# A change to a kernel

A Trainium2 kernel in Tile. Each change is traced through the code before it is run; then its result is given, and at the end why.

## The inputs

From the reference program:

~~~python
D_MODEL = 1024
BATCH = 1
SEQ = 512
DEPTH = 1
N_HEADS = 8
HEAD_DIM = 64
ATTN_WIDTH = N_HEADS * HEAD_DIM
MOBA_BLOCK = 256
MOBA_TOPK = 3
Q_BLOCK = 128
POOL_WINDOWS = (2, 4, 8, 16)
N_POOL_GROUPS = 4
POOL_WIDTH = D_MODEL // 2
POOL_GROUP = POOL_WIDTH // N_POOL_GROUPS
N_BUCKETS = 32
MAX_DISTANCE = 128
D_FF = 2816
CONV_WIDTH = 3
N_BRANCHES = 2
ALPHA = (2.0 * DEPTH) ** 0.25
BETA = (8.0 * DEPTH) ** -0.25
LN_EPS = 1e-5
IN_COLS = 3 * ATTN_WIDTH + POOL_WIDTH + N_BRANCHES * D_MODEL
NEG = -1e30
kernel_name = "hybrid_moba_pool_gated_deepnorm"
_drawn_inputs = setup_inputs
def setup_inputs(seed: int = 0) -> dict:
    key = jax.random.key(seed)
    ks = jax.random.split(key, 20)
    f32 = jnp.float32
    nrm = lambda k, shape, s: jax.random.normal(k, shape, f32) * s
    x = jax.random.normal(ks[0], (BATCH, SEQ, D_MODEL), f32)
    w_in = nrm(ks[1], (DEPTH, D_MODEL, IN_COLS), D_MODEL ** -0.5)
    col_scale = jnp.ones((IN_COLS,), f32).at[2 * ATTN_WIDTH:3 * ATTN_WIDTH].set(BETA)
    w_in = w_in * col_scale
    rel_bias = nrm(ks[2], (N_HEADS, N_BUCKETS), 0.5)
    w_pool_group = nrm(ks[3], (DEPTH, N_POOL_GROUPS, POOL_GROUP, POOL_GROUP), POOL_GROUP ** -0.5)
    pool_scale = 1.0 + nrm(ks[4], (DEPTH, POOL_WIDTH), 0.02)
    w_branch_attn = nrm(ks[5], (DEPTH, ATTN_WIDTH, D_MODEL), ATTN_WIDTH ** -0.5 * BETA)
    w_branch_pool = nrm(ks[6], (DEPTH, POOL_WIDTH, D_MODEL), POOL_WIDTH ** -0.5 * BETA)
    w_out = nrm(ks[7], (DEPTH, D_MODEL, D_MODEL), D_MODEL ** -0.5 * BETA)
    ln1_g = 1.0 + nrm(ks[8], (DEPTH, D_MODEL), 0.02)
    ln1_b = nrm(ks[9], (DEPTH, D_MODEL), 0.02)
    w_ffn_in = nrm(ks[10], (DEPTH, D_MODEL, 2 * D_FF), D_MODEL ** -0.5)
    conv_w = nrm(ks[11], (DEPTH, CONV_WIDTH, D_FF), CONV_WIDTH ** -0.5)
    conv_b = nrm(ks[12], (DEPTH, D_FF), 0.01)
    w_ffn_out = nrm(ks[13], (DEPTH, D_FF, D_MODEL), D_FF ** -0.5 * BETA)
    ln2_g = 1.0 + nrm(ks[14], (DEPTH, D_MODEL), 0.02)
    ln2_b = nrm(ks[15], (DEPTH, D_MODEL), 0.02)
    return {"x": x, "w_in": w_in, "rel_bias": rel_bias, "w_pool_group": w_pool_group,
            "pool_scale": pool_scale, "w_branch_attn": w_branch_attn, "w_branch_pool": w_branch_pool,
            "w_out": w_out, "ln1_g": ln1_g, "ln1_b": ln1_b, "w_ffn_in": w_ffn_in,
            "conv_w": conv_w, "conv_b": conv_b, "w_ffn_out": w_ffn_out,
            "ln2_g": ln2_g, "ln2_b": ln2_b}
def setup_inputs(seed=0):
    import zlib
    import numpy as np
    out = dict(_drawn_inputs(seed))
    spreads = {}
    factors = {'rel_bias': 8.0,
     'pool_scale': 25.232,
     'w_branch_attn': 3.195,
     'ln1_g': 2.857,
     'ln1_b': 2.706,
     'conv_b': 22.808,
     'ln2_g': 8.253,
     'ln2_b': 8.231}
    for name, (base, spread) in spreads.items():
        noise = np.random.default_rng([zlib.crc32(name.encode()), seed]).standard_normal(out[name].shape)
        drawn = base * np.exp(spread * noise) if base else spread * noise
        out[name] = __import__('jax').numpy.asarray(drawn.astype(out[name].dtype))
    for name, factor in factors.items():
        out[name] = (out[name] * factor).astype(out[name].dtype)
    return out
~~~

## The kernel

This version passes the check below. Parts that the changes do not touch are left out, as marked.

~~~python
import math
from contextlib import ExitStack
import concourse.bass as bass
import concourse.tile as tile
from concourse import mybir
from concourse._compat import with_exitstack
F32 = mybir.dt.float32
F32R = mybir.dt.float32r
AF = mybir.ActivationFunctionType
ALU = mybir.AluOpType
PSUM = bass.MemoryType.PSUM
P = 128
S = 512
D = 1024
KT = D // P
NT = S // P
H = 8
DH = 64
DFF = 2816
NF = DFF // P
POOL_WINDOWS = (2, 4, 8, 16)
N_BUCKETS = 32
MAX_DISTANCE = 128
ALPHA = 2.0 ** 0.25
EPS = 1e-5
NEG = -1e30
STRIP = 640
PAD = 16
LEAD = 3
RING = 5
SLOT = D + 64
BESIDE = 2
TMP = 7
PLAIN = (3, 2)
WARM = 7
RAW = 1
KH = NF // 2
TAIL = 8
GSEVEN = 1
BRANCH = (("z", 0), ("z", 1), ("z", 2), ("br", 6), ("o", 0), ("o", 1), ("o", 2), ("br", 7))
SEVEN = tuple(range(2, 19))
COVER = 4
AHEAD = {"A": 4, "X": 5, "D": 6}
EARLY = {("i", 1, "X"): 3, ("i", 1, "D"): 2, ("i", 2, "A"): 3, ("i", 2, "X"): 2, ("i", 2, "D"): 3}
SUMMED = (("i", 1),)
PRODUCTS = ("T3", "B11", "B21", "T1", "T2", "B22", "T4")
@with_exitstack
def layer_kernel(ctx: ExitStack, tc: tile.TileContext, xT, x, w_v, w_c, rel_bias, invcnt, w_group,
                 pscale, w_br, w_out, lnr, w_fi, convp, w_fo, out):
    nc = tc.nc
    const = ctx.enter_context(tc.tile_pool(name="const", bufs=1))
    wp = ctx.enter_context(tc.tile_pool(name="wp", bufs=1))
    edge = ctx.enter_context(tc.tile_pool(name="edge", bufs=1, side="right"))
    edge.tile([P, 8], F32, name="edge_t")
    actp = ExitStack()
    act = actp.enter_context(tc.tile_pool(name="act", bufs=1, side="right"))
    ps = ctx.enter_context(tc.tile_pool(name="ps", bufs=8, space=PSUM))
    dram = ctx.enter_context(tc.tile_pool(name="dram", bufs=1, space=bass.MemoryType.DRAM))
    def bank(name):
        return ps.tile([P, S], F32, tag="ps", name=name)
    def flip(v):
        (pst, pn), (_, n) = v.ap
        return bass.AP(tensor=v.tensor, offset=v.offset + P - 1, ap=[[pst, pn], [P, n // P], [-1, P]])
    def split(hi, lo, src, copy=None):
        if copy:
            copy(hi, src)
        else:
            state["hi"] = nc.scalar.activation(hi, src, AF.Copy)
        state["lo"] = nc.vector.tensor_tensor(lo, src, hi.bitcast(F32), op=ALU.subtract)
        return state["lo"]
# ... lines 71 to 73 left out
    at = {}
    pair_of = {}
    def add(key, *tiles):
        at[key] = len(chunks)
        chunks.extend(tiles)
    def add_seven(key, *two):
        pair_of[key] = two
        for q in "AXDY":
            add((*key, q), (key, q))
# ... lines 83 to 88 left out
    for n, j in fill:
        add((n, j), w_c[first[n] + j])
    for n, key in enumerate(BRANCH[:-1]):
        add(key, w_br[n])
    for f in range(GSEVEN, KT):
# ... lines 94 to 107 left out
    def slot(i, n, near=False):
        o = BESIDE if near else 0
        return tuple(wp.tile([P, SLOT], F32R, tag=f"w{q}", name=f"w{q}{i}", bufs=RING)[:, o:o + n]
                     for q in ("hi", "lo"))
    state = {"next": 0, "limit": WO0 - 1}
    def fetch(pool=None, early=None):
        i = state["next"]
        state["next"] = i + 1
        for q, ahead in AHEAD.items():
            while coming[q]:
# ... lines 118 to 122 left out
                with ExitStack() as held:
                    if (n, f, q) == ("i", 1, "X"):
                        held.enter_context(tc.issue_after(state["neg"].ins))
                    if (n, f, q) in (("i", 1, "D"), ("i", 2, "A"), ("i", 2, "X"), ("i", 2, "D")):
                        held.enter_context(tc.issue_after(state["plain"].ins))
                    if (n, f, q) == ("i", 2, "X"):
                        held.enter_context(tc.issue_after(state["sum"].ins))
# ... lines 130 to 135 left out
        raw = wp.tile([P, D], F32, tag="wraw", name=f"wraw{i}", bufs=3)
        if pool is None:
            hi, lo = slot(i, D, FI0 <= i < FI0 + COVER)
        else:
            hi = pool.tile([P, D], F32R, name=f"whi{i}")
            lo = pool.tile([P, D], F32R, name=f"wlo{i}")
        parts = 2 if early else 1
        for c in range(parts):
            sl = slice(c * (D // parts), (c + 1) * (D // parts))
            (nc.scalar if early else nc.sync).dma_start(raw[:, sl], chunks[i][:, sl])
            split(hi[:, sl], lo[:, sl], raw[:, sl])
# ... lines 147 to 153 left out
    def araw(f):
        return wp.tile([P, D], F32, tag="wraw", name=f"araw{f}", bufs=3)
    homes = {(n, "A"): araw for n in "igf"}
    def fetch_raw(key, q):
# ... lines 158 to 165 left out
        elif key in SUMMED:
            state["plain"] = nc.sync.dma_start(r[:, :S], u[:, :S])
        else:
            v = r.rearrange("p (a c) -> p a c", a=2)
            (pst, pn), (est, _) = u.ap
            state["plain"] = nc.sync.dma_start(
                v, bass.AP(tensor=u.tensor, offset=u.offset, ap=[[pst, pn], [0, 2], [est, S]]))
            state["acc"] = nc.gpsimd.dma_start(
                v, bass.AP(tensor=a.tensor, offset=a.offset, ap=[[pst, pn], [u.offset + S - a.offset, 2], [est, S]]),
                accum_op=ALU.add)
    def fetch_seven(i, key, q):
        n = S if q == "D" else D
        raw = raws[key, "A" if q == "Y" else q]
        if q == "X" and key in SUMMED:
            with tc.issue_after(state["Y"].ins):
                for c, o in ((slice(S, D), raws[key, "D"]), (slice(0, S), raws[key, "A"][:, :S])):
                    nc.vector.tensor_tensor(raw[:, c], raw[:, :S], o, op=ALU.add)
        if q == "Y":
            with ExitStack() as held:
                if key == ("f", COVER // 2):
                    held.enter_context(tc.issue_after(state["h"].ins))
                for c, o in ((slice(0, S), raws[key, "X"][:, S:]), (slice(S, D), raw[:, :S])):
                    nc.vector.tensor_tensor(raw[:, c], o, raw[:, c], op=ALU.add)
        hi, lo = slot(i, n, True)
# ... lines 190 to 194 left out
        return hi, lo
    def half(name, sl):
        return w_fo[int(name[1]) - 1, 2 - int(name[2])][:, sl]
    def piece(c):
        return slice(c * D, min((c + 1) * D, KH * S))
    def fetch_fo(i, name, c):
        sl = piece(c)
        n = sl.stop - sl.start
        step = {"T3": "=B11", "B11": "+B12", "T1": "+B22", "T2": "+B21", "T4": None}
        if name in step:
            raw = tw[:, sl]
        else:
            raw = wp.tile([P, D], F32, tag="wraw", name=f"wraw{i}", bufs=3)[:, :n]
            nc.sync.dma_start(raw, half(name, sl))
        hi, lo = slot(i, n)
        split(hi, lo, raw)
        then = step.get(name)
        if then and then[0] == "+":
            nc.gpsimd.dma_start(raw, half(then[1:], sl), accum_op=ALU.add)
        elif then:
            nc.sync.dma_start(raw, half(then[1:], sl))
        return hi, lo
    def weights(i):
        while state["next"] <= min(i + LEAD, state["limit"]):
            fetch()
        return ready[i]
    def mm3(out_, w, a, start, stop, pin=False, **kw):
        (wh, wl), (ah, al) = w, a
        ins = nc.tensor.matmul(out_, wh, ah, start=start, stop=False, **kw)
        if pin:
            tc.keep_in_program_order(ins)
        nc.tensor.matmul(out_, wh, al, start=False, stop=False, **kw)
        state["mm"] = nc.tensor.matmul(out_, wl, ah, start=False, stop=stop, **kw)
    def split3(v, a):
        return tuple(t.rearrange("p (a c) -> p a c", a=a) for t in v)
    t1, t2 = slice(0, 256), slice(256, 512)
    k1, k2 = slice(0, 4), slice(4, 8)
    parts = ("nT1", "T3", "nT2", "T4")
    def flush():
        if pending:
            pending.pop()()
    def t_form(n, tt, b11, b12, b21, b22, cut=True, c=slice(0, 256)):
        if n in ("nT1", "T3"):
            v, a = {"nT1": (b11, b11), "T3": (b12, b22)}[n]
            nc.vector.tensor_tensor(v, a, b12, op=ALU.subtract)
        else:
            v, a = {"nT2": (b22, b11), "T4": (b21, b22)}[n]
            nc.vector.scalar_tensor_tensor(v, a, -1.0, v, op0=ALU.mult, op1=ALU.subtract)
        if cut:
            split(*(t[:, :, c] for t in tt[n]), v)
        return v
    def s_mm(key, q, part, act_, b, start, pin=False):
        wh, wl = split3(weights(at[(*key, q)]), 4 if q == "D" else KT)
        for k in range(4):
            mm3(b, (wh[:, 4 * part + k, :], wl[:, 4 * part + k, :]), (act_[0][:, k, :], act_[1][:, k, :]),
                start and k == 0, k == 3, pin and k == 0, skip_group_check=not start)
    def seven_a(key, whole, y):
        ba, bc = (bank(f"s{q}{key[0]}{key[1]}") for q in "ac")
        s_mm(key, "A", 0, (whole[0][:, k1, t1], whole[1][:, k1, t1]), ba[:, 256:], True)
        nc.scalar.activation(y, ba[:, 256:], AF.Copy)
        s_mm(key, "A", 1, (whole[0][:, k2, t1], whole[1][:, k2, t1]), bc[:, :256], True)
        return ba, bc
    def seven(key, whole, tt, y, u, done, between=None, begun=None):
        ba, bc = begun or seven_a(key, whole, y)
        bb = bank(f"sb{key[0]}{key[1]}")
        chain, low, c11 = ba[:, 256:], bb[:, :256], bc[:, :256]
        def b_(k, t):
            return whole[0][:, k, t], whole[1][:, k, t]
        flush()
        s_mm(key, "X", 0, tt["T3"], low, True)
        state["low"] = nc.scalar.activation(u[:, t2], low, AF.Copy)
        s_mm(key, "Y", 0, tt["nT2"], chain, False)
        nc.scalar.activation(u[:, t1], chain, AF.Copy)
        s_mm(key, "D", 0, tt["T4"], low, False)
        nc.vector.tensor_tensor(u[:, t1], u[:, t1], low, op=ALU.add)
# ... lines 270 to 274 left out
        def close():
            s_mm(key, "Y", 1, b_(k2, t2), chain, False, between)
            done(ba, u)
        pending.append(close)
    xT_hi = act.tile([P, KT, S], F32R, tag="actT_hi", name="xT_hi")
    xT_lo = act.tile([P, KT, S], F32R, tag="actT_lo", name="xT_lo")
    keepp = ExitStack()
    keepz = keepp.enter_context(tc.tile_pool(name="keepz", bufs=1, reuse_waits="tile"))
    zT = keepz.tile([P, 4, S], F32, tag="zT", name="zT")
    quad = ExitStack()
    gq = quad.enter_context(tc.tile_pool(name="gq", bufs=1, side="right", reuse_waits="tile"))
    qraw = [gq.tile([P, D], F32, name=f"quad{n}") for n in range(4)]
    quads = [t.rearrange("p (k t) -> p k t", k=4) for t in qraw]
    gX, gD = gq.tile([P, D], F32, name="gX"), gq.tile([P, S], F32, name="gD")
    attn = ExitStack()
    av = attn.enter_context(tc.tile_pool(name="av", bufs=3, side="right", reuse_waits="tile"))
    strips = {}
    pooling = ExitStack()
    pb = pooling.enter_context(tc.tile_pool(name="pb", bufs=1, side="right", reuse_waits="tile"))
    wg = pb.tile([P, 4, P], F32, name="wg")
    phase = ExitStack()
    pw = phase.enter_context(tc.tile_pool(name="pw", bufs=1, reuse_waits="tile"))
    ti = {n: tuple(pw.tile([P, 4, 256], F32R, name=f"i{n}_{q}") for q in ("hi", "lo")) for n in parts}
    xr = [pw.tile([P, 4, S], F32, name=f"xr{n}") for n in range(2)]
    eps_t = const.tile([P, 1], F32, name="eps_t")
    nc.gpsimd.memset(eps_t, EPS)
    dummy = const.tile([P, 1], F32, name="dummy")
    nc.scalar.activation(dummy, eps_t, AF.Copy)
    wb_ = bank("warm_ps")
    for i in range(WARM):
        nc.tensor.matmul(wb_, *(nc.const_aps.tensor(1.0, [P, n], mybir.dt.bfloat16) for n in (P, S)),
                         start=True, stop=True)
    def load_x(kt, xk, c=slice(0, S), copy=None):
        state["x"] = nc.sync.dma_start(xk[:, c], xT[kt * P:(kt + 1) * P, c])
        state["xlo"] = split(xT_hi[:, kt, c], xT_lo[:, kt, c], xk[:, c], copy)
    for kt in range(KT):
        xk = xr[kt // 4][:, kt % 4, :]
        if kt == 0:
            load_x(kt, xk, slice(0, 256), nc.vector.tensor_copy)
            fetch(early=lambda: load_x(kt, xk, slice(256, 512), nc.vector.tensor_copy))
        else:
            load_x(kt, xk)
# ... lines 317 to 320 left out
    rel = const.tile([H, N_BUCKETS], F32, name="rel")
    nc.sync.dma_start(rel, rel_bias)
    cinv = const.tile([P, PAD], F32, name="cinv")
    nc.sync.dma_start(cinv, bass.AP(tensor=invcnt.tensor, offset=invcnt.offset, ap=[[0, P], [1, PAD]]))
    psc = const.tile([P, 4], F32, name="psc")
    nc.sync.dma_start(psc, pscale)
    cvp = const.tile([P, NF, 4], F32, name="cvp")
    nc.sync.dma_start(cvp, convp)
    ident = const.tile([P, P], F32, name="ident")
    nc.gpsimd.memset(ident, 1.0)
    nc.gpsimd.affine_select(ident, ident, pattern=[[-1, P]], base=0, channel_multiplier=1,
                            compare_op=ALU.is_equal, fill=0.0)
    nc.sync.dma_start(wg, w_group)
    behind.close()
    F_d = dram.tile([H, STRIP], F32, name="F_d")
    def load_strip(h):
        strips[h] = av.tile([P, S], F32, tag="strip", name=f"strip{h}", bufs=4)
        nc.gpsimd.dma_start(strips[h], bass.AP(tensor=F_d.tensor, offset=F_d.offset + h * STRIP,
                                               ap=[[1, P], [1, S]]))
    def make_table():
        F_sb = av.tile([P, S], F32, tag="strip", name="F_sb", bufs=4)
        (pst, pn), _ = rel.ap
        runs, lo_ = _bucket_runs(), 0
        while runs:
            b, n = runs.pop(0)
            step = 0
            if n == 1:
                while runs and runs[0] == [b + n, 1]:
                    step, n = -1, n + 1
                    runs.pop(0)
            at_ = rel.offset + b - step * (n - 1)
            nc.vector.tensor_copy(F_sb[:H, S - lo_ - n:S - lo_],
                                  bass.AP(tensor=rel.tensor, offset=at_, ap=[[pst, pn], [step, n]]))
            lo_ += n
        return F_sb
    def write_table(F_sb):
        nc.gpsimd.dma_start(F_d[:, :S], F_sb[:H, :])
    def write_end():
        neg = av.tile([P, S], F32, tag="strip", name="neg", bufs=4)
        nc.vector.memset(neg[:H, :STRIP - S], NEG)
        state["neg"] = nc.sync.dma_start(F_d[:, S:], neg[:H, :STRIP - S])
    state["limit"] = 3
    vv = av.tile([P, NT, H * DH], F32, name="vv", bufs=1)
    bs = [bank(f"v{j}") for j in range(NT)]
    for kt in range(KT):
        wh, wl = split3(weights(kt // 2), 2)
        wh, wl = wh[:, kt % 2, :], wl[:, kt % 2, :]
        xs_ = [(xT_hi[:, kt, j * P:(j + 1) * P], xT_lo[:, kt, j * P:(j + 1) * P]) for j in range(NT)]
        last = kt == KT - 1
        if last:
            for j in range(NT):
                mm3(bs[j], xs_[j], (wh, wl), False, True)
                nc.scalar.activation(vv[:, j, :], bs[j], AF.Copy)
        else:
            whole = RAW if kt == 0 else 0
            for j in range(whole):
                ins = nc.tensor.matmul(bs[j], xr[0][:, 0, j * P:(j + 1) * P], state["w0"], start=True, stop=False)
                tc.keep_in_program_order(ins)
            for n, (a, b) in enumerate(((0, 0), (1, 0), (0, 1))):
                for j in range(whole, NT):
                    ins = nc.tensor.matmul(bs[j], xs_[j][a], (wh, wl)[b], start=kt == 0 and n == 0, stop=False)
                    if kt == 0:
                        tc.keep_in_program_order(ins)
    gslot = {}
    dif = {}
    QK = {}
    def split_heads(p, *behind):
        qh, ql, kh, kl = QK[p] = [av.tile([P, S], F32R, tag=t, name=f"{t}_{p}", bufs=1)
                                  for t in ("qh", "ql", "kh", "kl")]
        with ExitStack() as held:
            for ins in behind:
                held.enter_context(tc.issue_after(ins.ins))
            for hi, lo, raw, scale in ((kh, kl, raw_k[p], -1.0), (flip(qh), flip(ql), raw_q[p], DH ** -0.5)):
                nc.scalar.activation(hi, raw, AF.Copy, scale=scale)
                nc.vector.scalar_tensor_tensor(lo, raw, scale, hi.bitcast(F32), op0=ALU.mult, op1=ALU.subtract)
    sums = {}
    def pool_sum(j, b, sign=1.0, eng=None):
        eng = eng or nc.gpsimd
        w = POOL_WINDOWS[j]
        pt = pb.tile([P, PAD + S], F32, tag="tmp", name=f"pt{j}", bufs=TMP)
        nc.gpsimd.memset(pt[:, :PAD], 0.0)
        state["pt"] = nc.scalar.activation(pt[:, PAD:], b, AF.Copy, scale=sign)
        cur, sh = pt, 1
        while sh < w:
            nxt = pb.tile([P, PAD + S], F32, tag="tmp", name=f"pw{j}_{sh}", bufs=TMP)
# ... lines 406 to 408 left out
        sums[j] = pt, cur
    def pool_dif(j, *behind):
        w = POOL_WINDOWS[j]
        pt, cur = sums.pop(j)
        with ExitStack() as held:
            for ins in behind:
                held.enter_context(tc.issue_after(ins.ins))
            d, x_ = cur[:, PAD:], pt[:, PAD:]
            nc.vector.tensor_tensor(d[:, :w - 1], d[:, :w - 1], cinv[:, :w - 1], op=ALU.mult)
            nc.vector.scalar_tensor_tensor(d[:, w - 1:], d[:, w - 1:], 1.0 / w, x_[:, w - 1:], op0=ALU.mult,
                                           op1=ALU.subtract)
            nc.vector.tensor_tensor(d[:, :w - 1], d[:, :w - 1], x_[:, :w - 1], op=ALU.subtract)
            dif[j] = d
    def pool_out(j):
        b = bank(f"zb{j}")
        nc.tensor.matmul(b, wg[:, j, :], dif[j], start=True, stop=True)
        nc.scalar.activation(zT[:, j, :], b, AF.Copy, scale=psc[:, j:j + 1])
    def in_tile(kind, j):
        wh, wl = split3(weights(at[kind, j]), KT)
        b = bank(f"{kind}{j}")
        for kt in range(KT):
            mm3(b, (wh[:, kt, :], wl[:, kt, :]), (xT_hi[:, kt, :], xT_lo[:, kt, :]), kt == 0, kt == KT - 1)
        if kind == "p":
            return b
        else:
            gslot[j] = gates[:, len(gslot), :]
            nc.scalar.activation(gslot[j], b, AF.Copy)
    blocks = [xr[k][:, :, t] for k in range(2) for t in (t1, t2)]
    with tc.issue_after(state["xlo"].ins):
        formed = [t_form(parts[0], ti, *blocks, cut=False)]
    formed += [t_form(n, ti, *blocks, cut=False) for n in parts[1:3]]
    for n in range(2):
        split(*ti[parts[n]], formed[n])
    state["limit"] = at["i", 0, "A"]
    with tc.issue_after(state["lo"].ins), tc.issue_after(state["hi"].ins):
        fetch()
    formed.append(t_form(parts[3], ti, *blocks, cut=False))
    for n in range(2, 4):
        split(*ti[parts[n]], formed[n])
# ... lines 448 to 462 left out
    def heads_done(p, ba):
        raw_q[p] = qraw[p][:, :S]
        state["copy"] = nc.scalar.activation(raw_q[p], ba, AF.Copy)
    Ps = {}
    nms = {}
    exps = {}
    PTs = {}
    copies = {}
    offs = [0, P, 3 * P, 6 * P]
    def scores(p, between=None):
        two = (2 * p, 2 * p + 1)
        dst = {}
        for h in two:
            if h + 2 < H:
                load_strip(h + 2)
            b01 = bank(f"sc{h}_01")
            dst[h] = [b01[:, :2 * P], b01[:, 2 * P:], bank(f"sc{h}_2")[:, :3 * P], bank(f"sc{h}_3")]
        qh, ql, kh, kl = QK[p]
        for i in range(NT):
            if between and i == NT - 1:
                between()
            n = max(2, i + 1) * P
            q = slice(i * P, (i + 1) * P)
            for m, (a, b) in enumerate(((ql, kh), (qh, kl), (qh, kh))):
                for e, h in enumerate(two):
                    own = slice(e * DH, (e + 1) * DH)
                    with ExitStack() as held:
                        if between and not (e or m or i):
                            held.enter_context(tc.issue_after(state["mm"].ins))
                        ins = nc.tensor.matmul(dst[h][i], a[own, q], b[own, :n], start=m == 0, stop=m == 2)
                    if e or m or i:
                        tc.keep_in_program_order(ins)
        for h in two:
            maxima(h, dst[h], state["add"] if between else None)
    def maxima(h, dst, behind):
        pp = aw.tile([P, 10 * P], F32, tag="pp", name=f"pp{h}")
        nm = aw.tile([P, NT], F32, tag="nm", name=f"nm{h}")
        rs = aw.tile([P, NT], F32, tag="rs", name=f"rs{h}")
        for i in range(NT):
            n = (i + 1) * P
            with ExitStack() as held:
                if behind and i == 2:
                    held.enter_context(tc.issue_after(behind.ins))
                nc.vector.tensor_tensor_reduce(out=pp[:, offs[i]:offs[i] + n], in0=dst[i][:, :n],
                                               in1=strips[h][:, S - n:], scale=1.0, scalar=-3.0e38,
                                               op0=ALU.add, op1=ALU.max, accum_out=nm[:, i:i + 1])
        nms[h] = nc.vector.tensor_scalar(nm, nm, -1.0, None, op0=ALU.mult)
        Ps[h] = pp, nm, rs
    def softmax(h):
        pp, nm, rs = Ps[h]
        for i in range(NT):
            n = (i + 1) * P
            exps[h] = nc.scalar.activation(pp[:, offs[i]:offs[i] + n], pp[:, offs[i]:offs[i] + n], AF.Exp,
                                           bias=nm[:, i:i + 1], accum_out=rs[:, i:i + 1])
    def normalize(h):
        pp, nm, rs = Ps[h]
        with ExitStack() as held:
            if h > 1:
                held.enter_context(tc.issue_after(copies[(h & ~1) - 2][1].ins))
            nc.vector.reciprocal(rs, rs)
        for i in range(NT):
            n = (i + 1) * P
            state["norm"] = nc.gpsimd.tensor_scalar(pp[:, offs[i]:offs[i] + n], pp[:, offs[i]:offs[i] + n], rs[:, i:i + 1], 1.0,
                                    op0=ALU.mult, op1=ALU.mult)
    begun = {}
    def own(n):
        return xr[1][:, 2, n % 2 * 256:n % 2 * 256 + 256]
    def begin(n):
        begun[n] = seven_a(("i", n), (xT_hi, xT_lo), own(n))
        flush()
    for n in range(1 + pairs):
        if n == 0:
            u, done = xr[1][:, 3, :], lambda ba, u: pool_sum(0, ba)
        else:
            u = raw_k[n - 1] = qraw[n - 1][:, S:]
            done = lambda ba, u, p=n - 1: heads_done(p, ba)
        seven(("i", n), (xT_hi, xT_lo), ti, own(n), u, done, begun=begun.get(n))
        if n == 0:
            behind_sum.close()
            pool_dif(PLAIN[0], state["Y"])
            pool_sum(PLAIN[1], second)
            with tc.issue_after(state["acc"].ins):
                write_table(table)
        elif n == 1:
            pool_out(PLAIN[0])
            pool_dif(PLAIN[1], state["add"])
            pool_dif(0, state["add"])
            pool_sum(1, xr[1][:, 3, :], -1.0)
            add1 = state["add"]
        elif n == 2:
            pool_out(PLAIN[1])
            pool_dif(1, add1)
            with tc.issue_after(state["acc"].ins):
                load_strip(0)
                load_strip(1)
            split_heads(0, state["add"], state["copy"])
        elif n == 3:
            pool_out(0)
            pool_out(1)
            pooling.close()
            aw = attn.enter_context(tc.tile_pool(name="aw", bufs=4, side="right", reuse_waits="tile"))
            scores(0, lambda: begin(pairs))
            split_heads(1)
    phase.close()
    keep = keepp.enter_context(tc.tile_pool(name="keep", bufs=1, reuse_waits="tile"))
    gates = keep.tile([P, H, S], F32, name="gates")
    oT_lo = keep.tile([P, 4, S], F32R, name="oT_lo")
    zT_hi = keep.tile([P, 4, S], F32R, name="zT_hi")
    zT_lo = keep.tile([P, 4, S], F32R, name="zT_lo")
    ap = attn.enter_context(tc.tile_pool(name="ap", bufs=2, reuse_waits="tile"))
    toff = {0: 0, 1: S, 3: S + 3 * P, 2: 2 * S}
    def trans(h):
        pp = Ps[h][0]
        PT = ap.tile([P, 10 * P], F32, tag="PT", name=f"PT{h}")
        bk = [bank(f"tr{h}_{n}") for n in range(3)]
        for kb in (0, 1, 3, 2):
            o = toff[kb]
            for i in range(kb, NT):
                c = o + (i - kb) * P
                nc.tensor.transpose(bk[c // S][:, c % S:c % S + P], pp[:, offs[i] + kb * P:offs[i] + (kb + 1) * P],
                                    ident)
        one = nc.scalar.activation(PT[:, :S], flip(bk[0]), AF.Copy)
        with ExitStack() as held:
            if h + 2 < H:
                held.enter_context(tc.issue_after(nms[h + 2].ins))
            nc.vector.tensor_copy(PT[:, S:2 * S], flip(bk[1]))
            copies[h] = one, nc.vector.tensor_copy(PT[:, 2 * S:], flip(bk[2][:, :2 * P]))
        PTs[h] = PT
    def pv(p, behind=False):
        b = bank(f"ob{p}")
        late_first = (2, 3, 1, 0)
        for kb in late_first:
            n = (NT - kb) * P
            for e in (1, 0):
                h = 2 * p + e
                state["pv"] = nc.tensor.matmul(b[e * DH:(e + 1) * DH, kb * P:], vv[:, kb, h * DH:(h + 1) * DH],
                                 PTs[h][:, toff[kb]:toff[kb] + n], start=kb == late_first[0],
                                 stop=kb == late_first[-1], skip_group_check=True)
                if behind:
                    tc.keep_in_program_order(state["pv"])
        split(oT_hi[:, p, :], oT_lo[:, p, :], b)
        state["o"] = state["hi"], state["lo"]
    branch = {}
    def br_mm(f, br, b=None, ks=range(4), pin=False):
        key, o = (("br", f), 4 * br) if f >= 6 else (("oz"[br], f // 2), f % 2 * 4)
        wh, wl = split3(weights(at[key]), KT)
        b = b or bank(f"br{f}_{br}")
        for k in ks:
            src = (zT_hi[:, k, :], zT_lo[:, k, :]) if br else (oT_hi[:, k, :], oT_lo[:, k, :])
            mm3(b, (wh[:, o + k, :], wl[:, o + k, :]), src, k == 0, k == 3, pin and k == ks[0])
        return b
    def early_fetch(h, limit):
        state["limit"] = limit
        n = min(h + 3 - h % 2, H - 1)
        with ExitStack() as held:
            for ins in (nms[n], exps[n], *copies.get(h, copies.get(h - 1, ()))):
                held.enter_context(tc.issue_after(ins.ins))
            weights(limit)
    def early_branch(f):
        t = branch[f, 1] = gates[:, 2 * GSEVEN + f, :]
        nc.vector.tensor_copy(t, br_mm(f, 1))
    with tc.issue_after(state["low"].ins):
        softmax(0)
    normalize(0)
    with tc.issue_after(exps[0].ins):
        flush()
    softmax(1)
    normalize(1)
    for h in range(H):
        pair, late = divmod(h, 2)
        if not late and h + 2 < H:
            scores(pair + 1)
            if h:
                pv(pair - 1, True)
            if h + 4 < H:
                split_heads(pair + 2, nms[h + 3])
            for n in range(2):
                softmax(h + 2 + n)
        if fill:
            state["limit"] = at["z", 0]
            in_tile(*fill.pop(0))
        elif h < H - 1:
            early_fetch(h, at["z", 0] + h // 2)
            early_branch(h - 2 * GSEVEN)
        with ExitStack() as held:
            if h and not late:
                if h + 2 >= H:
                    pv(pair - 1)
                held.enter_context(tc.issue_after(state["pv"].ins))
            trans(h)
        if not late and h + 2 < H:
            for n in range(2):
                normalize(h + 2 + n)
        if h in (3, 5):
            i = h // 2 - 1
            tc.keep_in_program_order(nc.sync.dma_start(
                out[i * P:(i + 1) * P, :], bass.AP(tensor=lnr.tensor, offset=lnr.offset + 3 * D, ap=[[0, P], [1, D]])))
        if h == 0:
            with tc.issue_after(nms[2].ins), tc.issue_after(exps[0].ins):
                for k in range(4):
                    split(zT_hi[:, k, :], zT_lo[:, k, :], zT[:, k, :])
            oT_hi = keepz.tile([P, 4, S], F32R, tag="zT", name="oT_hi")
        if h == 5:
            with tc.issue_after(state["norm"].ins):
                for n, (k, t) in enumerate(((k1, t1), (k1, t2), (k2, t1), (k2, t2))):
                    nc.gpsimd.dma_start(quads[n], xT[k.start * P:k.stop * P, t].rearrange("(k p) t -> p k t", p=P))
                homes["g", "X"], homes["g", "D"] = lambda f: gX, lambda f: gD
# ... lines 670 to 680 left out
    bp = bra.enter_context(tc.tile_pool(name="bp", bufs=1, reuse_waits="tile"))
    more = bp.tile([P, 7, S], F32, name="more")
    product = bp.tile([P, S], F32, name="product")
    second = bp.tile([P, D], F32, name="second")
# ... lines 685 to 688 left out
    gx = quad.enter_context(tc.tile_pool(name="gx", bufs=1, reuse_waits="tile"))
    tg = {"nT1": tuple(gx.tile([P, 4, 256], F32R, name=f"gnT1_{q}") for q in ("hi", "lo"))}
    gx.tile([P, 256], F32, name="gx_gap")
    for n in parts[1:]:
        tg[n] = tuple(gx.tile([P, 4, 256], F32R, name=f"g{n}_{q}") for q in ("hi", "lo"))
    state["limit"] = at["o", 2]
    with tc.issue_after(copies[H - 1][0].ins), tc.issue_after(copies[H - 1][1].ins):
        weights(state["limit"])
    state["limit"] = WO0 - 1
    mts = {}
    def merged(f, a, b):
        nc.gpsimd.tensor_tensor(a, b, a, op=ALU.add)
        mts[f] = a
    unused = [more[:, n, :] for n in range(7)]
    forms = list(parts)
    order = [(6, 1), (6, 0)] + [(f, 0) for f in range(6)]
    for n, (f, br) in enumerate(order):
        if f < GSEVEN:
            with tc.issue_after(state["o"][0].ins):
# ... lines 708 to 713 left out
        else:
            t = branch[f, br] = unused.pop(0)
            nc.scalar.activation(t, b, AF.Copy)
        if n and forms:
            with tc.issue_after(state["o"][1].ins):
# ... lines 719 to 726 left out
    def gate_done(f, ba, u):
        if f < KT - 1:
            for br, v, scale in ((0, ba, 1.0), (1, u, -1.0)):
                nc.scalar.activation(v, v, AF.Sigmoid, scale=scale)
                nc.vector.tensor_tensor(branch[f, br], branch[f, br], v, op=ALU.mult)
            merged(f, branch[f, 0], branch[f, 1])
            unused.append(branch[f, 1])
        else:
            for br, v, scale in ((0, ba, 1.0), (1, u, -1.0)):
                gslot[8 * br + f] = unused.pop(0)
                nc.scalar.activation(gslot[8 * br + f], v, AF.Sigmoid, scale=scale)
    last_bank = []
    def first_half():
        last_bank.append(br_mm(KT - 1, 1, None, range(2), True))
    for f in range(GSEVEN, KT):
        if f == KT - 1:
            state["limit"] = WO0 + RING - 1
        own = slice(f % 2 * 256, f % 2 * 256 + 256)
        seven(("g", f), (xT_hi, xT_lo), tg, product[:, own], qraw[0][:, f % 2 * S:(f % 2 + 1) * S],
              lambda ba, u, f=f: gate_done(f, ba, u), first_half if f == KT - 1 else None)
    bz = br_mm(f, 1, last_bank[0], range(2, 4), True)
    flush()
    quad.close()
    ext = actp.enter_context(tc.tile_pool(name="ext", bufs=1, side="right"))
    mx_hi = act.tile([P, KT, S], F32R, tag="actT_hi", name="mx_hi")
    mx_lo = act.tile([P, KT, S], F32R, tag="actT_lo", name="mx_lo")
# ... lines 753 to 760 left out
    hw = ctx.enter_context(tc.tile_pool(name="hw", bufs=1, reuse_waits="tile"))
    xs = hw.tile([P, NT, D], F32, name="xs")
    for i in range(NT):
        nc.gpsimd.dma_start(xs[:, i, :], x[i * P:(i + 1) * P, :])
    def ln_rows(r):
        t = hw.tile([P, 2, D], F32, tag="lnb", name=f"lnb{r}")
        nc.gpsimd.dma_start(t, bass.AP(tensor=lnr.tensor, offset=lnr.offset + r * D, ap=[[0, P], [D, 2], [1, D]]))
        nc.gpsimd.tensor_scalar(t[:, 0, :], t[:, 0, :], -0.5, None, op0=ALU.mult)
        return t
    lnb = ln_rows(0)
    ypool = ctx.enter_context(tc.tile_pool(name="ypool", bufs=1, reuse_waits="tile"))
    ytiles = [ypool.tile([P, S], F32, name=f"y{j}") for j in range(2)]
    hp = ExitStack()
    hTp = hp.enter_context(tc.tile_pool(name="hTp", bufs=1, reuse_waits="tile"))
    hT_hi = hTp.tile([P, KT, S], F32R, name="hT_hi")
    hT_lo = hTp.tile([P, KT, S], F32R, name="hT_lo")
    hr = ExitStack()
    hraw = hr.enter_context(tc.tile_pool(name="hr", bufs=1, reuse_waits="tile")).tile([P, KT, S], F32, name="hraw")
    st = const.tile([P, NT, 4, 6], F32, name="st")
    mv = const.tile([P, NT, 2], F32, name="mv")
    rstd = const.tile([P, NT, 2], F32, name="rstd")
    def add_residual(i, c0, c1, b):
        sl = xs[:, i, c0:c1]
        nc.vector.scalar_tensor_tensor(sl, sl, ALPHA, b, op0=ALU.mult, op1=ALU.add)
        for q in range(c0 // 256, c1 // 256):
            nc.vector.bn_stats(st[:, i, q, :], xs[:, i, q * 256:(q + 1) * 256])
    def moments(i):
        mu, var = mv[:, i, 0:1], mv[:, i, 1:2]
        nc.vector.bn_aggr(mv[:, i, :], st[:, i].rearrange("p a b -> p (a b)"))
        nc.scalar.activation(rstd[:, i, 0:1], var, AF.Sqrt, bias=eps_t)
        shifted = st[:, i, 0, 0:1]
        nc.vector.tensor_scalar(shifted, var, EPS, None, op0=ALU.add)
        return mu, shifted
    def invert(i, var, pin=lambda ins: ins):
        r, t = rstd[:, i, 0:1], rstd[:, i, 1:2]
        pin(nc.vector.reciprocal(r, r))
        pin(nc.vector.scalar_tensor_tensor(t, r, var, r, op0=ALU.mult, op1=ALU.mult))
        pin(nc.vector.scalar_tensor_tensor(t, t, 3.0, r, op0=ALU.subtract, op1=ALU.mult))
        return t
    def centre(i, c, mu, src=None):
        return nc.vector.scalar_tensor_tensor(xs[:, i, c], xs[:, i, c] if src is None else src, mu, lnb[:, 0, c],
                                              op0=ALU.subtract, op1=ALU.mult)
    def rescale(i, c, r):
        return nc.vector.scalar_tensor_tensor(xs[:, i, c], xs[:, i, c], r, lnb[:, 1, c], op0=ALU.mult, op1=ALU.add)
    left, right, most, rest = (slice(a, b) for a, b in ((0, 512), (512, D), (512, 768), (768, D)))
    def scale_out(i):
        mu, var = moments(i)
        centre(i, slice(0, D), mu)
        r = invert(i, var)
        nc.scalar.activation(xs[:, i, :], xs[:, i, :], AF.Copy, scale=r)
        nc.gpsimd.dma_start(out[i * P:(i + 1) * P, :], xs[:, i, :], accum_op=ALU.add)
    def share_out(i):
        mu, var = moments(i)
        centre(i, slice(0, D), mu)
        r = invert(i, var)
        nc.scalar.activation(xs[:, i, right], xs[:, i, right], AF.Copy, scale=r)
        rescale(i, left, r)
        nc.gpsimd.tensor_tensor(xs[:, i, right], xs[:, i, right], lnb[:, 1, right], op=ALU.add)
    def finish(i, b):
        pin = tc.keep_in_program_order
        pin(nc.vector.bn_stats(st[:, i, 3, :], b))
        mu, var = moments(i)
# ... lines 823 to 831 left out
    def ln1_vec(i, wb):
        for n in range(2):
            add_residual(i, n * 512, (n + 1) * 512, wb[n])
        mu, var = moments(i)
        for c in (left, right):
            centre(i, c, mu)
        r = invert(i, var)
        for c in (left, right):
            state["ln"] = rescale(i, c, r)
    def ln1_T(i):
        for n in range(2):
            b = bank(f"ht{i}_{n}")
            for k in range(4):
                kt = 4 * n + k
                nc.tensor.transpose(b[:, k * P:(k + 1) * P], xs[:, i, kt * P:(kt + 1) * P], ident)
            b = b.rearrange("p (a c) -> p a c", a=4)
            split(hT_hi[:, 4 * n:4 * n + 4, i * P:(i + 1) * P], hT_lo[:, 4 * n:4 * n + 4, i * P:(i + 1) * P], b)
            nc.scalar.activation(hraw[:, 4 * n:4 * n + 4, i * P:(i + 1) * P], b, AF.Copy)
    def wo_mm(wb, i, k):
        wh, wl = ready[WO0 + k]
        t = slice(i * P, (i + 1) * P)
        for n in range(2):
            c = slice(n * 512, (n + 1) * 512)
            mm3(wb[n], (mx_hi[:, k, t], mx_lo[:, k, t]), (wh[:, c], wl[:, c]), k == 0, k == KT - 1)
    wb = {i: [bank(f"wo{i}_{n}") for n in range(2)] for i in range(2)}
    for k in range(KT):
        while state["next"] < min(WO0 + KT, WO0 + k + 1 + LEAD):
            fetch(ext if state["next"] >= WO0 + RING else None)
        for i in range(2):
            wo_mm(wb[i], i, k)
# ... lines 862 to 876 left out
    def fi_mm(j, b, t):
        wh, wl = split3(weights(at["f", j // 2, "au"[j % 2]]), KT)
        for kt in range(KT):
            mm3(b[:, t], (wh[:, kt, :], wl[:, kt, :]), (hT_hi[:, kt, t], hT_lo[:, kt, t]), kt == 0, kt == KT - 1)
    def gated(j, a, u, sign=None):
        y = ytiles[j % 2]
        nc.scalar.activation(y, a, AF.Identity, bias=cvp[:, j, 3:4], scale=cvp[:, j, 2:3])
        nc.vector.scalar_tensor_tensor(y[:, 1:], a[:, :S - 1], cvp[:, j, 1:2], y[:, 1:], op0=ALU.mult, op1=ALU.add)
        nc.vector.scalar_tensor_tensor(y[:, 2:], a[:, :S - 2], cvp[:, j, 0:1], y[:, 2:], op0=ALU.mult, op1=ALU.add)
        nc.scalar.activation(y, y, AF.Gelu)
        if sign:
            nc.vector.scalar_tensor_tensor(fT[:, j, :], y, sign, u, op0=ALU.mult, op1=ALU.mult)
        else:
            nc.vector.tensor_tensor(fT[:, j, :], y, u, op=ALU.mult)
    def side(kh, c, t):
        return fT[:, kh * KH + c.start:kh * KH + c.stop, t]
    def side_split(n, c, src):
        split(sd[n][0][:, c, :], sd[n][1][:, c, :], src)
    def rd(c):
        return rb if c.start == 8 else ra[:, c, :]
    actp.close()
    fw = ctx.enter_context(tc.tile_pool(name="fw", bufs=1, side="right", reuse_waits="tile"))
    fT = fw.tile([P, NF, S], F32, name="fT")
    spp = ExitStack()
    sp = spp.enter_context(tc.tile_pool(name="sp", bufs=1, side="right", reuse_waits="tile"))
    tt = {n: tuple(sp.tile([P, 4, 256], F32R, name=f"{n}_{q}") for q in ("hi", "lo"))
          for n in ("nT1", "T3", "nT2", "T4")}
    NC = (KH + 1) // 2
    cuts = [slice(k, min(k + 4, KH)) for k in range(0, KH, 4)]
    tail = {COVER // 2 + n: NF - 3 * (n + 1) for n in range(4)}
    def x_home(f):
        if f in tail:
            return fT[:, tail[f]:tail[f] + 2, :].rearrange("p a c -> p (a c)")
        return xu.tile([P, D], F32, tag="xraw", name=f"xraw{f}", bufs=2)
    def d_home(f):
        return fT[:, tail[f] + 2, :] if f in tail else xu.tile([P, S], F32, tag="draw", name=f"draw{f}", bufs=2)
# ... lines 913 to 917 left out
    def first(f):
        n = min(tail.values()) - 1
        return fT[:, n, f % 2 * 256:f % 2 * 256 + 256]
    def forms(i):
        c = slice(i % 2 * P, i % 2 * P + P)
        a, b = (slice(o + c.start, o + c.stop) for o in (0, 256))
        for n in parts:
            t_form(n, tt, *(hraw[:, k, t] for k in (k1, k2) for t in (a, b)), c=c)
# ... lines 926 to 948 left out
    xu = xus.enter_context(tc.tile_pool(name="xu", bufs=1, reuse_waits="tile"))
    last = max(SEVEN)
    for f in SEVEN:
        y = first(f) if f in tail else xu.tile([P, 256], F32, tag="p1", name=f"p1f{f}", bufs=2)
# ... lines 953 to 955 left out
    for f in range(last + 1, NF):
        for j in range(2 * f, 2 * f + 2):
            hb[j] = bank(f"fi{j}")
            fi_mm(j, hb[j], slice(0, S))
            if pending:
                pending.pop()()
                xus.close()
                spp.close()
                sq = ctx.enter_context(tc.tile_pool(name="sq", bufs=1, side="right", reuse_waits="tile"))
                tw = sq.tile([P, KH * S], F32, name="tw")
                sd = [tuple(sq.tile([P, KH, 256], F32R, name=f"sd0_{q}") for q in ("hi", "lo"))]
                rb = sq.tile([P, 3, 256], F32, name="rb")
                ra = hw.tile([P, 8, 256], F32, tag="lnb", name="ra")
                pieces = list(range(NC))
                early = list(cuts)
            for n in pieces[:2]:
                c = piece(pieces.pop(0))
                nc.sync.dma_start(tw[:, c], half("B22", c))
                nc.gpsimd.dma_start(tw[:, c], half("B12", c), accum_op=ALU.add)
        gated(f, hb[2 * f], hb[2 * f + 1])
        for c in early[:1 + (f == last + 1 and NF - last <= len(cuts))]:
            early.pop(0)
            nc.vector.tensor_tensor(rd(c), side(0, c, t1), side(0, c, t2), op=ALU.subtract)
            side_split(0, c, rd(c))
            spread.append(c)
        for c in list(spread):
            if f >= KH + c.stop - 1 and (f > last + 1):
                spread.remove(c)
                nc.vector.tensor_tensor(side(0, c, t2), side(1, c, t2), side(0, c, t2), op=ALU.subtract)
# ... lines 985 to 989 left out
    fp = ctx.enter_context(tc.tile_pool(name="fp", bufs=1, reuse_waits="tile"))
    sd.append(tuple(fp.tile([P, KH, 256], F32R, name=f"sd1_{q}") for q in ("hi", "lo")))
    def prep_b22(c):
        nc.vector.scalar_tensor_tensor(rd(c), rd(c), -1.0, side(1, c, t1), op0=ALU.mult, op1=ALU.subtract)
        side_split(1, c, rd(c))
    prep = [lambda c: side_split(1, c, side(0, c, t1)),
# ... lines 996 to 999 left out
            lambda c: side_split(0, c, side(1, c, t2)),
            None]
    def operands(n, i, k):
        wh, wl = ready[FO0 + n * NC + k // 2]
        o = (k % 2) * S
        t = slice(i * P, (i + 1) * P)
        h, l = sd[n % 2]
        return (h[:, k, t], l[:, k, t]), wh[:, o:o + S], wl[:, o:o + S]
    def fo_mm(n, b, i, k, start, stop, c=slice(0, S), skip=False):
        a, wh, wl = operands(n, i, k)
        mm3(b, a, (wh[:, c], wl[:, c]), start, stop, skip_group_check=skip)
    def product(n, bs, start=True):
        for k in range(KH):
            if k % 2 == 0:
                weights(FO0 + n * NC + k // 2)
            if prep[n] and k % 4 == 1:
                prep[n](cuts[k // 4])
            for i in range(2):
                fo_mm(n, bs[i], i, k, start and k == 0, k == KH - 1, skip=not start)
    def gather(i, c0, c1, b, sign, first, last):
        sl = xs[:, i, c0:c1]
        if first:
            nc.vector.scalar_tensor_tensor(sl, sl, ALPHA, b, op0=ALU.mult,
                                           op1=ALU.add if sign > 0 else ALU.subtract)
        else:
            nc.vector.tensor_tensor(sl, sl, b, op=ALU.add if sign > 0 else ALU.subtract)
        if last:
            for q in range(c0 // 256, c1 // 256):
                nc.vector.bn_stats(st[:, i, q, :], xs[:, i, q * 256:(q + 1) * 256])
    def gather_all(bs, *parts):
        for i in range(2):
            for row, col, sign, first, last in parts:
                gather(2 * row + i, col * S, (col + 1) * S, bs[i], sign, first, last)
    def store(i):
        for eng, cs in ((nc.sync, left), (nc.scalar, right)):
            eng.dma_start(out[i * P:(i + 1) * P, cs], xs[:, i, cs])
# ... lines 1036 to 1058 left out
    def last_mm(k, c):
        fo_mm(6, cut[c], 1, k, k == 0 and not c, k == KH - 1, slice(c * 256, (c + 1) * 256), c > 0)
    kc = KH - TAIL
    for k in range(KH):
# ... lines 1063 to 1077 left out
def _bucket_runs():
    b = _bucket_of_dist()
    runs = []
    for v in b:
        if runs and runs[-1][0] == v:
            runs[-1][1] += 1
        else:
            runs.append([int(v), 1])
    return runs
def _bucket_of_dist():
    import numpy as np
    n = np.arange(S)
    max_exact = N_BUCKETS // 2
    nf = np.maximum(n, 1).astype(np.float64)
    large = max_exact + np.floor(np.log(nf / max_exact) / math.log(MAX_DISTANCE / max_exact)
                                 * (N_BUCKETS - max_exact) + 1e-9).astype(np.int64)
    return np.where(n < max_exact, n, np.minimum(large, N_BUCKETS - 1))
def kernel(x, w_in, rel_bias, w_pool_group, pool_scale, w_branch_attn, w_branch_pool, w_out, ln1_g, ln1_b,
# ... lines 1096 to 1102 left out
    def cols(w):
        k, n = w.shape
        return c(w.reshape(k // P, P, n // P, P).transpose(2, 1, 0, 3)).reshape(n // P, P, k)
    def branches(*two):
        w = cols(np.concatenate(two, axis=0)).reshape(KT, P, 2, D // 2)
        half = {"o": 0, "z": 1}
        tiles = [w[j].reshape(P, D) if n == "br" else np.concatenate([w[2 * j + e, :, half[n]] for e in range(2)], axis=1)
                 for n, j in BRANCH]
        return c(np.stack(tiles))
# ... lines 1112 to 1132 left out
    args = {n: nc.dram_tensor(f"in_{n}", a.shape, mybir.dt.from_np(a.dtype), kind="ExternalInput").ap()
            for n, a in arrays.items()}
    out = nc.dram_tensor("out_0", (S, D), F32, kind="ExternalOutput").ap()
# ... lines 1136 to 1140 left out
~~~

## The check

Each version is built for the chip and then run in the instruction-level simulator with its race detector on. The run must end, and the outputs must be finite and agree with the reference within bounds. A version can fail by a data race, a semaphore race, a deadlock, NaN or inf, wrong values, a read of memory that it has not written, or a refusal by the build. The simulator fills memory that was never written with NaN and refuses most reads of bytes that still belong to an earlier tile. Tile gives a tile its slot at its first write; tiles of one tag take their slots in the order in which the code first writes them, while other ready work may be reordered; a deadlock over slots is found when the kernel is built.

## Change 1, to the kernel above

~~~diff
--- before.py
+++ after.py
@@ -575,12 +575,21 @@
         pp = Ps[h][0]
         PT = ap.tile([P, 10 * P], F32, tag="PT", name=f"PT{h}")
         bk = [bank(f"tr{h}_{n}") for n in range(3)]
+        blocks = {n: [] for n in range(3)}
         for kb in (0, 1, 3, 2):
-            o = toff[kb]
             for i in range(kb, NT):
-                c = o + (i - kb) * P
-                nc.tensor.transpose(bk[c // S][:, c % S:c % S + P], pp[:, offs[i] + kb * P:offs[i] + (kb + 1) * P],
-                                    ident)
+                c = toff[kb] + (i - kb) * P
+                blocks[c // S].append((c % S, offs[i] + kb * P))
+        rows = [(n, blk) for n in range(3) for blk in blocks[n]]
+        late = [(n, blk) for n, a, b in ((1, 0, 3), (2, 0, 2), (0, 0, 4), (1, 3, 4)) for blk in blocks[n][a:b]]
+        ins = None
+        for two in zip(rows, late):
+            for e, (n, (c, o)) in enumerate(two):
+                own_ = slice(e * DH, (e + 1) * DH)
+                ins, last = nc.tensor.transpose(bk[n][:, c + e * DH:c + (e + 1) * DH], pp[own_, o:o + P],
+                                                ident[own_, own_]), ins
+                if last:
+                    tc.keep_in_program_order(ins)
         one = nc.scalar.activation(PT[:, :S], flip(bk[0]), AF.Copy)
         with ExitStack() as held:
             if h + 2 < H:
~~~

### Trace

1. The single hunk lies in `trans(h)`.
- The ten 128×128 transposes are removed. A table `blocks` of (bank column, `pp` column) per bank and two orderings, `rows` and `late`, are built.
- Twenty transposes are issued in pairs. Input is `pp[own_, o:o + P]` ([64,128]), identity is `ident[own_, own_]` ([64,64]), output is `bk[n][:, c + e * DH:c + (e + 1) * DH]` ([128,64]). All but the first get `keep_in_program_order`.
- Touched: PSUM tag "ps" tiles `tr{h}_0..2`, `pp`, `ident`. The evacuation copies, pools and tile counts are unchanged.

2. The table, with `offs = [0, 128, 384, 768]` and `toff = {0: 0, 1: 512, 3: 896, 2: 1024}`:
- kb=0, i=0..3: c = 0, 128, 256, 384, bank 0: (0,0), (128,128), (256,384), (384,768).
- kb=1, i=1..3: c = 512, 640, 768, bank 1: (0,256), (128,512), (256,896).
- kb=3, i=3: c = 896, bank 1: (384, 768+384 = 1152).
- kb=2, i=2,3: c = 1024, 1152, bank 2: (0,640), (128,1024).

The largest read ends at 1152+128 = 1280 = `10 * P`, the width of `pp`. These are the pairs the removed loop formed.

3. Does `zip` drop a block? `rows` has 4+4+2 = 10 entries. `late` has `blocks[1][0:3]`, `blocks[2][0:2]`, `blocks[0][0:4]` and `blocks[1][3:4]`, so 3+2+4+1 = 10, each block once. Half e=0 follows `rows`, half e=1 follows `late`, and every block gets both halves.

4. Values. Rows 0..63 of a `pp` block, transposed, give columns c..c+63. Rows 64..127 give columns c+64..c+127. That equals the full transpose's layout. `ident` is filled by `memset` and by `affine_select` with `pattern=[[-1, P]]`, `channel_multiplier=1`, `is_equal`, so the ones stand at partition = column, and `ident[64:128, 64:128]` is a 64×64 identity. Banks 0 and 1 are written over all 512 columns and bank 2 over 256, exactly what `flip(bk[2][:, :2 * P])` reads. No unwritten column is read.

5. Operand legality. Both SBUF operands start at partition 0 for e=0 and at 64 for e=1; the output starts at partition 0. The Trainium skill, "TensorE: Matmul & The Clock Gate", requires the tile position to match the start partitions, at 0, 32, 64 or 96; that holds. The dtype is fp32, the output is PSUM and lies inside one bank. The consequence is that e=0 and e=1 are different row tiles of the array, which can run concurrently.

6. The hazard. The Trainium skill, "PSUM — Partial Sum Buffer", says different row tiles must not access one bank at the same time and that software has to synchronise them; it records the collision error for two such writes into one bank × quadrant. Each output here covers all 128 partitions, hence all four quadrants. Tile gives two TensorE instructions queue order only, which does not suffice across row tiles; its remedy is one PSUM tile per row tile. In this change both halves write every `bk[n]`.

7. The issue sequence, as (row tile, bank, first column):
- trip 0: #0 (lo, b0, 0), #1 (hi, b1, 64)
- trip 1: #2 (lo, b0, 128), #3 (hi, b1, 192)
- trip 2: #4 (lo, b0, 256), #5 (hi, b1, 320)
- trip 3: #6 (lo, b0, 384), #7 (hi, b2, 64)
- trip 4: #8 (lo, b1, 0), #9 (hi, b2, 192)
- trip 5: #10 (lo, b1, 128), #11 (hi, b0, 64)
- trip 6: #12 (lo, b1, 256), #13 (hi, b0, 192)
- trip 7: #14 (lo, b1, 384), #15 (hi, b0, 320)
- trip 8: #16 (lo, b2, 0), #17 (hi, b0, 448)
- trip 9: #18 (lo, b2, 128), #19 (hi, b1, 448)

8. Do neighbours share a bank? The banks in order are 0,1,0,1,0,1,0,2,1,2,1,0,1,0,1,0,2,0,2,1. No two adjacent instructions match. Distance two is always the same row tile. The closest same-bank pairs across row tiles are hi b1 #5 to lo b1 #8 (between them #6 lo, #7 hi), lo b0 #6 to hi b0 #11, hi b2 #9 to lo b2 #16, and lo b1 #14 to hi b1 #19.

9. Is the tightest pair, #5 and #8, kept apart? No semaphore lies between them: `keep_in_program_order` fixes issue order, and step 6 shows Tile adds no wait. What remains is the engine's own order. The TensorE page states that matmuls start and end in program order, and that overlap arises between different row groups. #7 uses the same 64 rows as #5, so its stream follows that of #5. #8 starts after #7 and shares rows with #6, so it follows #6's stream as well. By that account #5 has streamed its 64 columns before #8 begins, and writes land in issue order. The stream of #8 can overlap only #7 and #9, both in bank 2, while #8 is in bank 1.

10. What step 9 leaves open. A transpose still drains for about 128 cycles after its last column, while each stream here is only 64 columns long. #8 has the same fill depth to cross before its first write, so its writes trail those of #5 by at least one stream. How many intervening instructions count as synchronisation between row tiles, the Trainium skill does not say. The margin is one full instruction of each row tile.

11. Does the order hold as written? `ins, last = transpose(...), ins` evaluates the right side first, so `last` is the previous instruction, None for #0. #1 to #19 are pinned, the same pattern as `if e or m or i` in `scores`, where row tiles alternate over separate banks. Should #0 be placed apart from the chain, it is lo b0, and the first hi write to bank 0 is #11; pinning #1 behind it in program order removes that case.

12. Neighbours outside the loop. Before #0 stand `pv`, `br_mm` or `in_tile` matmuls, on other live "ps" tiles and so other banks. After #19 come `scores`, `in_tile` or `br_mm` matmuls or the next `trans`, with fresh tiles whose slots wait on earlier releases, which depend on the evacuation copies. The copies read each bank after all its writers through Tile's dependencies.

13. Written-bits. The removed loop already packed up to four transposes per bank with nothing accumulating. Each new transpose writes columns of its own once, and a later clear of bits leaves the data intact, so halving the width changes no value.

14. Slots. First writes now go b0, b1, b2 at #0, #1, #7, still in tile order. All three banks were needed by one TensorE run before, whose earlier slot holders were released by work traced earlier. `pv` is pinned ahead through `issue_after(state["pv"].ins)`, unchanged. Bank 1 is merely taken three instructions sooner, which creates no cycle with eight slots and evacuations on other engines.

15. Weighing. Values, coverage, shapes and slots close. The only candidate fault is a PSUM bank conflict between row tiles, and it is possible rather than certain. The riskiest access is #8, a low-row write into `bk[1]` three instructions after the high-row write #5. The line `late = ... ((1, 0, 3), (2, 0, 2), (0, 0, 4), (1, 3, 4))` together with `keep_in_program_order` keeps every overlapping pair in different banks. A pass is forecast, with a bank-conflict race as the main alternative.

Verdict before the run: it passes the check (chance of passing: 60 in 100).

### Result

The version failed with a data race.

~~~text
PsumBankConflict: PSUM bank conflict (core 0): PE WRITE(tr0_1_1242) and the earlier PE WRITE(tr0_1_1242) both use PSUM bank 3, partitions 0-31, and nothing orders them: the earlier instruction is PE instruction #658 and engine PE is only synchronized with PE instructions through #615. PSUM collision: two Tensor Engine matmuls from different row tiles (stationary operands at SBUF partitions 64 and 0, tiling mode 64x128) write the same PSUM bank quadrant (partitions 0-127 and 0-127) without ordering. The PE array runs different row tiles of one tiling mode concurrently; on trn2 this is NRT error 1004 (PSUM_COLLISION) at 4 or more fp32 columns per matmul and silently wrong sums at 1-2 columns.
Prior Instruction I-1249 :  PE Matmult wait:S[Pool_49]>=17 out=[dt.float32@tr0_1_1242_set+320:[[512, 128], [1, 64]]] in=[dt.float32@ident_182_set+8256:[[128, 64], [1, 64]], dt.float32@pp0_1010_set+82816:[[1280, 64], [1, 128]]] start_tensor_calc=True stop_tensor_calc=True is_transpose=True tile_size=(64, 128) tile_position=(64, 0) 
Current Instruction I-1252 :  PE Matmult out=[dt.float32@tr0_1_1242_set:[[512, 128], [1, 64]]] in=[dt.float32@ident_182_set:[[128, 64], [1, 64]], dt.float32@pp0_1010_set+256:[[1280, 64], [1, 128]]] start_tensor_calc=True stop_tensor_calc=True is_transpose=True tile_size=(64, 128) tile_position=(0, 0) 
~~~

## Trying a fix

Both accesses write `tr0_1`. The prior one, I-1249, has output column 320, rows from 64 and `pp` column 82816 - 64 * 1280 = 896, so it is #5. The current one, I-1252, has column 0, rows from 0 and `pp` column 256, so it is #8. Step 7 places them so; step 9 wrongly took the instructions between as ordering. PE is synchronized only through #615, before #658. `late` and `rows` put both row tiles into every bank, so the other pairs in step 8 share the fault. Each row tile needs banks of its own. A half has ten blocks of 64 columns, 640 in all, hence two banks per row tile. Reordering alone adds no wait. `scores` already separates its row tiles by bank.

~~~diff
--- before.py
+++ after.py
@@ -59,7 +59,7 @@
     def bank(name):
         return ps.tile([P, S], F32, tag="ps", name=name)
-    def flip(v):
+    def flip(v, w=P):
         (pst, pn), (_, n) = v.ap
-        return bass.AP(tensor=v.tensor, offset=v.offset + P - 1, ap=[[pst, pn], [P, n // P], [-1, P]])
+        return bass.AP(tensor=v.tensor, offset=v.offset + w - 1, ap=[[pst, pn], [w, n // w], [-1, w]])
     def split(hi, lo, src, copy=None):
         if copy:
@@ -575,26 +575,23 @@
         pp = Ps[h][0]
         PT = ap.tile([P, 10 * P], F32, tag="PT", name=f"PT{h}")
-        bk = [bank(f"tr{h}_{n}") for n in range(3)]
-        blocks = {n: [] for n in range(3)}
-        for kb in (0, 1, 3, 2):
-            for i in range(kb, NT):
-                c = toff[kb] + (i - kb) * P
-                blocks[c // S].append((c % S, offs[i] + kb * P))
-        rows = [(n, blk) for n in range(3) for blk in blocks[n]]
-        late = [(n, blk) for n, a, b in ((1, 0, 3), (2, 0, 2), (0, 0, 4), (1, 3, 4)) for blk in blocks[n][a:b]]
+        bk = [bank(f"tr{h}_{n}") for n in range(4)]
+        rows = [offs[i] + kb * P for kb in (0, 1, 3, 2) for i in range(kb, NT)]
         ins = None
-        for two in zip(rows, late):
-            for e, (n, (c, o)) in enumerate(two):
+        for g, o in enumerate(rows):
+            n, c = g * DH // S * 2, g * DH % S
+            for e in range(2):
                 own_ = slice(e * DH, (e + 1) * DH)
-                ins, last = nc.tensor.transpose(bk[n][:, c + e * DH:c + (e + 1) * DH], pp[own_, o:o + P],
+                ins, last = nc.tensor.transpose(bk[n + e][:, c:c + DH], pp[own_, o:o + P],
                                                 ident[own_, own_]), ins
                 if last:
                     tc.keep_in_program_order(ins)
-        one = nc.scalar.activation(PT[:, :S], flip(bk[0]), AF.Copy)
+        PTv = PT.rearrange("p (g c) -> p g c", g=10)
+        one = nc.scalar.activation(PTv[:, :8, DH:], flip(bk[0], DH), AF.Copy)
         with ExitStack() as held:
             if h + 2 < H:
                 held.enter_context(tc.issue_after(nms[h + 2].ins))
-            nc.vector.tensor_copy(PT[:, S:2 * S], flip(bk[1]))
-            copies[h] = one, nc.vector.tensor_copy(PT[:, 2 * S:], flip(bk[2][:, :2 * P]))
+            nc.vector.tensor_copy(PTv[:, :8, :DH], flip(bk[1], DH))
+            nc.vector.tensor_copy(PTv[:, 8:, DH:], flip(bk[2][:, :P], DH))
+            copies[h] = one, nc.vector.tensor_copy(PTv[:, 8:, :DH], flip(bk[3][:, :P], DH))
         PTs[h] = PT
     def pv(p, behind=False):
~~~

Low rows now write only banks 0 and 2 of the four, high rows only 1 and 3. Slot reuse waits for the evacuation copies. Reversal sends low columns to the second 64 of each `PT` block and high columns to the first, so the 1280 columns keep their values. The fourth bank adds pressure on eight slots, but its predecessors depend only on earlier work. The strided copies and slot timing are the remaining risks; a pass is likely. Chance of passing: 82 in 100.

The patched version passed the check.

The run confirms that banks split by row tile, the half-width reversal and a fourth bank per head pass the race detector, the slot allocation and the value comparison; the patched version was not run on a chip. The patch cures the fault and keeps the twenty half transposes alternating. It gives up the three-bank packing: each head now takes four of the eight slots and four evacuation copies. No other printed place needs mending.

## Why change 1 failed

The rule comes from the message and from the Trainium skill, "PSUM — Partial Sum Buffer": different row tiles must not access one bank at the same time, and software has to synchronise them. Before the change each transpose read all 128 partitions, so every writer of a bank was of one row tile.

On a chip a real overlap at 4 or more fp32 columns per matmul, as here, raises error 1004. Whether these two writes overlap on silicon was not run.

The trace in hindsight. Step 6 stated the deciding rule and observed that "both halves write every `bk[n]`". Step 8 picked out the right pair, and the sequence in step 7 recounts correctly.

Step 9 went wrong. After conceding "No semaphore lies between them", it argued "By that account #5 has streamed its 64 columns before #8 begins". Start and end in program order do not put one matmul's start behind another's completion.

Step 10 noticed the drain but settled for a margin of one instruction per row tile, and step 15 turned that into a pass. The check fails on missing order, not on measured overlap, so "possible rather than certain" was wrong: the output tile was chosen by `n` and not by `e`, with no wait. Step 11's likeness to `scores` covers only the pinning, because there each `e` owns its banks. Had step 15 applied step 6's remedy, one PSUM tile per row tile, it would have forecast the race.

To carry over. When a change splits TensorE writes into row tiles of one tiling mode (operands starting at different partitions), check that no two row tiles write one quadrant of a PSUM bank, or that a wait for the earlier write's completion or an explicit drain stands before the later write. One PSUM tile per row tile is the simple way to meet this. Staggering in program order is not synchronisation.
